# Forward pass of a mixed-attention transformer ending in a product-key expert layer

A Trainium2 kernel in Tile, and a series of changes to it. Each change is traced through the code, then its result is given.

The residual `self.x` stays in SBUF as [128, 8, 256] while convolution, attention, feed-forward and memory stages add to it; weights stream in a planned order and are split into high and low F32R parts, so that each product with them is three matmuls. The last stage fills `grid` with the expert pre-activations and then `expert_sums` runs 64 turns. The value rows of each turn are gathered by indirect DMA from the GpSimd queue into two `room()` tiles, which rotate over six slots (three of tag "v", one each of "xh", "xl" and "q"). `second` and `weights` build the scaled weights through the three `mmps` banks, and `add` accumulates 32 turns into a pair of PSUM banks that `finish` adds to the residual, which it normalises and stores. Data dependencies and slot releases order the engines, and `act` adds edges so that activation-table loads and their users follow code order.

## The inputs

The reference program's inputs, by name, type and shape:

~~~text
x: float32 [1, 256, 1024]
p: float32 [2, 1, 256, 256]
positions: int32 [1, 256]
mix_norm: float32 [2, 1024]
ffn_norm: float32 [2, 1024]
ffn_w_up: float32 [2, 1024, 5632]
ffn_conv_w: float32 [2, 3, 5632]
ffn_conv_b: float32 [2, 5632]
ffn_w_down: float32 [2, 2816, 1024]
ple_norm: float32 [2, 1024]
ple_w_gate: float32 [2, 1024, 1024]
ple_w_proj: float32 [2, 256, 1024]
hy_w_in: float32 [1, 1024, 2304]
hy_q_norm: float32 [1, 64]
hy_k_norm: float32 [1, 64]
hy_sinks: float32 [1, 8]
hy_conv_w: float32 [1, 3, 512]
hy_w_out: float32 [1, 1024, 1024]
gla_w_in: float32 [1, 1024, 3088]
gla_w_gate_up: float32 [1, 16, 512]
gla_gate_bias: float32 [1, 512]
gla_o_norm: float32 [1, 256]
gla_w_out: float32 [1, 1024, 1024]
mem_2: float32 [1, 256, 1024]
positions_2: int32 [1, 256]
norm_mix_g_2: float32 [1, 1024]
w_in_2: float32 [1, 1024, 4936]
da_lambda_2: float32 [1, 4, 64]
da_subln_g_2: float32 [1, 128]
w_branch_a_2: float32 [1, 512, 1024]
w_branch_b_2: float32 [1, 512, 1024]
gate_bias_2: float32 [1, 2048]
w_out_2: float32 [1, 1024, 1024]
norm_mem_g_2: float32 [1, 1024]
mem_kv_norm_g_2: float32 [1, 1024]
w_mem_q_2: float32 [1, 1024, 512]
w_mem_kv_2: float32 [1, 1024, 1024]
w_mem_o_2: float32 [1, 512, 1024]
norm_ffn_g_2: float32 [1, 1024]
peer_w_q_2: float32 [1, 1024, 1024]
peer_sub_keys_2: float32 [1, 8, 2, 128, 64]
peer_u_2: float32 [1, 16384, 1024]
peer_v_2: float32 [1, 16384, 1024]
final_norm_g_2: float32 [1024]
~~~

## The kernel

This version passes the check below. Parts that the changes do not touch are left out, as marked.

~~~python
import numpy as np
from contextlib import ExitStack
import concourse.bass as bass
from concourse import mybir
F32 = mybir.dt.float32
F32R = mybir.dt.float32r
BF16 = mybir.dt.bfloat16
I32 = mybir.dt.int32
U32 = mybir.dt.uint32
AF = mybir.ActivationFunctionType
OP = mybir.AluOpType
AX = mybir.AxisListType
PSUM = bass.MemoryType.PSUM
T = 256
AHEAD = 2
D = 1024
KD = 8
NFF = 22
NEG = -1.0e30
EPS = 1e-6
_SETS = {AF.Exp: 6, AF.Ln: 6, AF.Gelu: 10, AF.Sin: 9}
def _nblk(w, c0):
    return w[:, c0 : c0 + 128].reshape(8, 128, 128).transpose(1, 0, 2)
def _kblk(w, k):
    return w[k * 128 : (k + 1) * 128, :]
def _vblk(w, i):
    return w.reshape(8, 128, 512)[2 * i : 2 * i + 2].transpose(1, 0, 2)
def _n4blk(w, m):
    return w.reshape(4, 128, 8, 128)[:, :, 2 * m : 2 * m + 2].transpose(1, 2, 0, 3)
def _pair_heads(w, axis):
    order = [h * 64 + d for j in range(4) for h in (j, j + 4) for d in range(64)]
    return np.take(w, order, axis=axis)
# ... lines 33 to 39 left out
    def ffn(l):
        p = []
        for j in range(NFF):
            p += [("up", l, j), ("up", l, NFF + j)]
            if j >= 2:
                p += [("down", l, j - 2)]
        return p + [("down", l, NFF - 2), ("down", l, NFF - 1)]
# ... lines 47 to 140 left out
_SMALL = [
# ... lines 142 to 147 left out
_SOFF = {}
# ... lines 149 to 152 left out
NSMALL = _n
def _pack_small(inp):
    f = {k: np.asarray(v) for k, v in inp.items()}
    def cols(v):
        return v.reshape(-1, 128).T
    parts = {
# ... lines 159 to 164 left out
        "hyq": np.tile(f["hy_q_norm"][0], 2)[:, None], "hyk": np.tile(f["hy_k_norm"][0], 2)[:, None],
        "sinks": np.tile(f["hy_sinks"][0][None, :], (128, 1)),
# ... lines 167 to 175 left out
    parts["freq1"] = np.tile(i1, 4)[:, None]
    one = np.concatenate([i2, i2, np.zeros(48, np.float32)])
    parts["freq2"] = np.tile(one, 2)[:, None]
    return np.ascontiguousarray(np.concatenate([parts[k].astype(np.float32) for k, _ in _SMALL], axis=1))
_CONST = [("ident", 128), ("ones", 128), ("iota", 128)]
_CONST2 = [("ones64", 128), ("perm1", 128), ("perm2", 128), ("tri", 128), ("wmask", 256), ("gla", 7 * 128)]
def _constants():
# ... lines 183 to 186 left out
    c["iota"] = np.tile(i[None, :], (128, 1))
# ... lines 188 to 217 left out
    def fm(x):
        return np.ascontiguousarray(x.T.reshape(-1, 128, x.shape[0]).transpose(1, 0, 2).reshape(128, -1))
# ... lines 220 to 239 left out
class _Kernel:
    def __init__(self, ctx, tc, A, out, stop=None):
        self.ctx, self.tc, self.nc, self.A, self.out, self.stop = ctx, tc, tc.nc, A, out, stop
        self.uid = 0
        self.tasks, self.due = [], None
        self.plan, self.wi, self.raw, self.parted, self.wraw, self.whl = _weight_plan(), 0, [], [], [], []
        self.act_set, self.act_load, self.act_users = None, None, []
    def name(self, s):
        self.uid += 1
        return f"{s}_{self.uid}"
    def weight_pools(self, stack, raw_bufs, hl_bufs, side="left"):
        raw = stack.enter_context(self.tc.tile_pool(name=self.name("wraw"), bufs=raw_bufs, side=side))
        hl = stack.enter_context(self.tc.tile_pool(name=self.name("whl"), bufs=hl_bufs, side=side))
        self.wraw = self.wraw + [raw] * raw_bufs
        self.whl = self.whl + [hl] * hl_bufs
    def fetch(self):
        i = len(self.raw)
        raw = self.wraw[i % len(self.wraw)].tile([128, 1024], F32, tag="raw", name=self.name("raw"))
        self.nc.sync.dma_start(raw, self.A["wts"][i])
        self.raw.append(raw)
    def ahead(self, n):
        nc = self.nc
        for i in range(len(self.parted), min(self.wi + n, len(self.plan))):
# ... lines 263 to 265 left out
            hi = pool.tile([128, 1024], F32R, tag="whi", name=self.name("whi"))
            lo = pool.tile([128, 1024], F32R, tag="wlo", name=self.name("wlo"))
            self.split(hi, lo, self.raw[i])
            self.parted.append((hi, lo))
    def wblock(self, *key):
        i = self.wi
        assert self.plan[i] == key, (self.plan[i], key)
        self.ahead(1)
        self.wi += 1
        return self.parted[i]
    def start(self, gen):
        if next(gen, self) is not self:
            self.tasks.append(gen)
    def tick(self):
        for g in list(self.tasks):
            if next(g, self) is self:
                self.tasks.remove(g)
    def drain(self):
        while self.tasks:
            self.tick()
    def act(self, out, in_, func, **kw):
# ... lines 287 to 289 left out
        if group != self.act_set:
            ld = nc.scalar.add_instruction(
                mybir.InstLoadActFuncSet(name=nc.get_next_instruction_name(), act_func_set_id=group, ins=[], outs=[]))
            for name in self.act_users:
                tc.add_manual_dep(ld.ins, name, nosync, reason="tables in use")
            self.act_set, self.act_load, self.act_users = group, ld, []
        r = nc.scalar.activation(out, in_, func, **kw)
        tc.add_manual_dep(r.ins, self.act_load.ins.name, nosync, reason="tables loaded")
        self.act_users.append(r.ins.name)
        return r
    def mm3(self, ps, wh, wl, xh, xl, first, last):
        mm = self.nc.tensor.matmul
        mm(ps, lhsT=wh, rhs=xh, start=first, stop=False, skip_group_check=True)
        mm(ps, lhsT=wh, rhs=xl, start=False, stop=False, skip_group_check=True)
        mm(ps, lhsT=wl, rhs=xh, start=False, stop=last, skip_group_check=True)
    def mmps(self, shape=(128, 256), tag="mm"):
        return self.psum_mm.tile(list(shape), F32, tag=tag, name=self.name("mm"))
    def accps(self, shape=(128, 2, 256)):
        return self.psum_acc.tile(list(shape), F32, tag="acc", name=self.name("acc"))
# ... lines 309 to 333 left out
    def acc4(self):
        t = [self.accps() for _ in range(4)]
        return [t[n // 2][:, n % 2] for n in range(8)]
    def kblock(self, acc, xh, xl, first, last, *key):
        wh, wl = self.wblock(*key)
        for n in range(8):
            c = slice(n * 128, n * 128 + 128)
            self.mm3(acc[n], wh[:, c], wl[:, c], xh, xl, first and n % 2 == 0, last)
        self.ahead(AHEAD)
        self.tick()
    def split(self, hi, lo, x):
        self.nc.scalar.copy(hi, x)
        self.nc.vector.tensor_tensor(lo, x, hi, op=OP.subtract)
    def sm(self, key, j=0, w=1):
        o = _SOFF[key] + j
        return self.small[:, o : o + w]
    def sumsq(self, pool, x, n, ssq, eng=None):
        nc = self.nc
        sq = pool.tile([128, T], F32, tag="sq", name=self.name("sq")) if n else ssq
# ... lines 353 to 358 left out
    def rstd(self, out, ps, n):
        nc = self.nc
        self.act(out, ps, AF.Ln, scale=1.0 / n, bias=self.eps[: out.shape[0]])
        self.act(out, out, AF.Exp, scale=-0.5)
    def bcast_rstd(self, pool, ssq, ones, n, tag="rstd", out=None):
        ps = self.psum_sm.tile([128, T], F32, tag="sm", name=self.name("st"))
        self.nc.tensor.matmul(ps, lhsT=ones, rhs=ssq, start=True, stop=True)
        r = pool.tile([128, T], F32, tag=tag, name=self.name("rs")) if out is None else out
        self.rstd(r, ps, n)
        return r
    def col_rstd(self, pool, ssq):
        ps = self.accps((128, 2))
        for tt in range(2):
            self.nc.tensor.matmul(ps[:, tt : tt + 1], lhsT=ssq[:, tt * 128 : tt * 128 + 128],
                                  rhs=self.ones[:, 0:1], start=True, stop=True)
        r = pool.tile([128, 2], F32, tag="rcol", name=self.name("rc"))
        self.rstd(r, ps[:, 0:2], D)
        return r
    def prep_tile(self, x, n, gain, ssq, xh, xl, eng=None):
        nc = self.nc
        g = self.sm(gain, n) if isinstance(gain, str) else gain[:, n : n + 1]
        nc.scalar.activation(xh[:, n], x, AF.Copy, scale=g)
        nc.vector.scalar_tensor_tensor(xl[:, n], x, g, xh[:, n], op0=OP.mult, op1=OP.subtract)
        self.sumsq(self.tmp, x, n, ssq, eng)
    def parts(self, pool):
        return [pool.tile([128, KD, T], F32R, tag=t, name=self.name(t)) for t in ("xh", "xl")]
    def begin_norm(self, which=None):
        if which is not None:
            self.cur = which
        self.nrm = self.sets[self.cur]
        self.ssq = self.nrm.tile([128, T], F32, tag="ssq", name=self.name("ssq"))
        self.rs = self.nrm.tile([128, T], F32, tag="rstd", name=self.name("rs"))
        self.xh, self.xl = self.parts(self.nrm)
    def end_norm(self):
        self.due = self.nrm, self.ssq, self.rs
    def finish_norm(self):
        if self.due:
            pool, ssq, rs = self.due
            self.due = None
            self.bcast_rstd(pool, ssq, self.ones, D, out=rs)
    def residual(self, acc, gain):
        self.begin_norm()
        for n in range(8):
            self.nc.vector.tensor_tensor(self.x[:, n], self.x[:, n], acc[n], op=OP.add)
            self.prep_tile(self.x[:, n], n, gain, self.ssq, self.xh, self.xl)
        self.end_norm()
    def rope_tables(self, pool, cs, which, freq):
        nc = self.nc
        t = pool.tile([128, 4, T], F32, tag="rt", name=self.name("rt"))
# ... lines 408 to 421 left out
    def rope(self, pool, out, x, cs, perm):
# ... lines 423 to 425 left out
        u = pool.tile([128, T], F32, tag="ru", name=self.name("ru"))
        w = pool.tile([128, T], F32, tag="rw", name=self.name("rw"))
# ... lines 428 to 430 left out
    def softmax(self, pool, ps, nh, K, scale, sink=None, normalise=True):
        nc = self.nc
        st = pool.tile([128, 4, 4], F32, tag="sst", bufs=4, name=self.name("sst"))
# ... lines 434 to 442 left out
        e = pool.tile([128, 512], F32, tag="sme", bufs=4, name=self.name("sme"))
# ... lines 444 to 454 left out
    def transpose_bank(self, pool, blocks, tag="pT", t=None):
# ... lines 456 to 460 left out
        if t is None:
            t = pool.tile([128, 4, 128], F32, tag=tag, name=self.name("tp"))
# ... lines 463 to 481 left out
        def turn(b):
            tt, g, js = banks[b]
            blocks = [e[b][:, i, kt * 128 : kt * 128 + 128] for i in range(len(js)) for kt in range(tt + 1)]
            pT[b] = self.transpose_bank(p1, blocks, f"pT{b}")
# ... lines 486 to 504 left out
    def tok_major(self, pool, x, tag):
        t = self.transpose_bank(pool, [x[:, 0:128], x[:, 128:256]], tag)
        return t
    def run(self):
        nc, tc, ctx = self.nc, self.tc, self.ctx
        A = self.A
        cp = ctx.enter_context(tc.tile_pool(name="const", bufs=1))
        xp = ctx.enter_context(tc.tile_pool(name="xp", bufs=1))
        set_a = ctx.enter_context(tc.tile_pool(name="nrma", bufs=1))
        self.tmp = ctx.enter_context(tc.tile_pool(name="tmp", bufs=2))
        self.wstack = ctx.enter_context(ExitStack())
        self.weight_pools(self.wstack, 3, 3, "right")
        self.psum_acc = ctx.enter_context(tc.tile_pool(name="pacc", bufs=4, space=PSUM))
        self.psum_mm = ctx.enter_context(tc.tile_pool(name="pmm", bufs=3, space=PSUM))
        self.psum_sm = ctx.enter_context(tc.tile_pool(name="psm", bufs=1, space=PSUM))
        c1 = cp.tile([128, 384], F32, name="c1t")
        self.eps = cp.tile([128, 1], F32, name="epst")
        self.last = cp.tile([128, 16], F32, name="lastg")
        xin = A["x"].rearrange("p (k t) -> p k t", k=KD)
        self.x = xp.tile([128, KD, T], F32, name="xres")
        nc.vector.memset(self.eps, EPS)
        self.ident, self.ones, self.iota = c1[:, 0:128], c1[:, 128:256], c1[:, 256:384]
        with ExitStack() as s1:
            c2p = s1.enter_context(tc.tile_pool(name="const2", bufs=1))
            self.sets = [set_a, s1.enter_context(tc.tile_pool(name="nrmb", bufs=1))]
            self.small = c2p.tile([128, NSMALL], F32, name="small")
            self.weight_pools(s1, 3, 1)
            c2 = c2p.tile([128, 640 + 7 * 128 + 128], F32, name="c2t")
            self.pos = c2p.tile([128, 2, T], I32, name="post")
# ... lines 534 to 547 left out
            self.cs2 = c2p.tile([128, 2, T], F32, name="cs2t")
            self.pp = c2p.tile([128, KD, T], F32, name="pp")
# ... lines 550 to 577 left out
    def done(self, s):
        if self.stop == s:
            self.nc.sync.dma_start(self.out, self.x.rearrange("p k t -> p (k t)"))
            return True
        return False
    def hy_stage(self):
        nc, tc = self.nc, self.tc
        with tc.tile_pool(name="hy1", bufs=1) as p1, tc.tile_pool(name="hy2", bufs=2) as p2, \
                tc.tile_pool(name="hy4", bufs=4) as p4:
            q = p1.tile([128, 4, T], F32, name="hyq")
            k = p1.tile([128, T], F32, name="hyk")
            cs1 = p1.tile([128, 2, T], F32, name="cs1t")
            oh, ol = self.parts(self.sets[1 - self.cur])
            def qk(dst, ps, gain):
                t = p4.tile([128, T], F32, tag="qkt", name=self.name("qkt"))
                nc.vector.tensor_tensor(t, ps, self.rs, op=OP.mult)
                sq = p4.tile([128, T], F32, tag="qks", name=self.name("qks"))
# ... lines 595 to 600 left out
            def tables():
                self.rope_tables(p1, cs1, 0, "freq1")
                yield
                yield
                yield
                self.rope_tables(p1, self.cs2, 1, "freq2")
            def use(i, ps):
                if i == 0:
                    self.start(tables())
                self.start(qk(q[:, i - 1] if i else k, ps, self.sm("hyq" if i else "hyk")))
            self.nblocks(self.xh, self.xl, [("hy", "k")] + [("hy", "q", j) for j in range(4)], use)
            ps = self.nblock(self.xh, self.xl, "hy", "v")
            vt = p2.tile([128, T], F32, tag="vt", name=self.name("vt"))
            nc.vector.tensor_tensor(vt, ps, self.rs, op=OP.mult)
            cpad = [p1.tile([128, 2 + T], F32, name=f"cpad{i}") for i in range(2)]
            for c in cpad:
                nc.gpsimd.memset(c[:, 0:2], 0.0)
            def conv(j):
                cc = p2.tile([128, T], F32, tag="cc", name=self.name("cc"))
                nc.vector.tensor_tensor(cc, self.nblock(self.xh, self.xl, "hy", "cc", j), self.rs, op=OP.mult)
                cx = p2.tile([128, T], F32, tag="cx", name=self.name("cx"))
# ... lines 622 to 624 left out
                cv = p2.tile([128, T], F32, tag="cv", name=self.name("cv"))
# ... lines 626 to 629 left out
                cb = p2.tile([128, T], F32, tag="cb", name=self.name("cb"))
# ... lines 631 to 649 left out
    def ple_proj(self, pool, l):
        nc = self.nc
        p = pool.tile([128, 2, T], F32, tag="pin", name=self.name("pin"))
        ph = pool.tile([128, 2, T], F32R, tag="pinh", name=self.name("pinh"))
        pl = pool.tile([128, 2, T], F32R, tag="pinl", name=self.name("pinl"))
# ... lines 655 to 665 left out
    def ffn_stage(self, l, next_gain):
        nc, tc = self.nc, self.tc
        with tc.tile_pool(name="ff1", bufs=1) as p1, tc.tile_pool(name="ff2", bufs=4) as p2:
            pads = [p1.tile([128, 2 + T], F32, name=f"fpad{l}_{i}") for i in range(6)]
# ... lines 670 to 673 left out
            def down(last):
                nonlocal acc
                first = acc is None
                if first:
                    acc = self.acc4()
                j, fh, fl = pend.pop(0)
                self.kblock(acc, fh, fl, first, last, "down", l, j)
            cvs = {}
            def use(half, j, ps):
# ... lines 683 to 685 left out
                cv = p2.tile([128, T], F32, tag=f"cv{half}", name=self.name("fcv"))
# ... lines 687 to 693 left out
                ge = p2.tile([128, T], F32, tag="ge", name=self.name("ge"))
                self.act(ge, cvs[0], AF.Gelu)
                nc.gpsimd.tensor_tensor(ge, ge, cvs[1], op=OP.mult)
                fh = p2.tile([128, T], F32R, tag="fh", name=self.name("fh"))
                fl = p2.tile([128, T], F32R, tag="fl", name=self.name("fl"))
# ... lines 699 to 709 left out
    def ple_stage(self, l, next_gain):
        nc, tc = self.nc, self.tc
        with tc.tile_pool(name="pl2", bufs=3) as p2:
            xh, xl, rs = self.xh, self.xl, self.rs
            self.begin_norm(1 - self.cur)
            def use(n, ps):
                z = p2.tile([128, T], F32, tag="z", name=self.name("z"))
                nc.vector.tensor_tensor(z, ps, rs, op=OP.mult)
                self.sigmoid(z, z)
                nc.gpsimd.tensor_tensor(z, z, self.pp[:, n], op=OP.mult)
                nc.vector.tensor_tensor(self.x[:, n], self.x[:, n], z, op=OP.add)
                self.prep_tile(self.x[:, n], n, next_gain, self.ssq, self.xh, self.xl, nc.vector)
            self.nblocks(xh, xl, [("pleg", l, n) for n in range(8)], use)
            self.end_norm()
    def gla_stage(self):
        nc, tc = self.nc, self.tc
        with tc.tile_pool(name="gl1", bufs=1) as p1:
            xh, xl, rs = self.xh, self.xl, self.rs
            g = p1.tile([128, 4, T], F32, name="gcum")
            q = p1.tile([128, 4, T], F32, name="glaq")
            k = p1.tile([128, 4, T], F32, name="glak")
            v = p1.tile([128, 2, D], F32, name="glav")
            with tc.tile_pool(name="gl0", bufs=1) as p0, tc.tile_pool(name="gl02", bufs=2) as p02:
                def use(i, ps):
                    if i % 2 == 0:
                        nc.vector.scalar_tensor_tensor(q[:, i // 2], ps, 128.0 ** -0.5, rs, op0=OP.mult, op1=OP.mult)
                    else:
                        nc.vector.tensor_tensor(k[:, i // 2], ps, rs, op=OP.mult)
                    if i == 0:
                        self.start(self.gla_gate(p0, p02, g))
# ... lines 740 to 744 left out
            with tc.tile_pool(name="gl3", bufs=1) as p3, tc.tile_pool(name="gl2", bufs=2) as p2:
# ... lines 746 to 761 left out
                for j in range(8):
                    ps = self.nblock(xh, xl, "gla", "og", j)
                    z = p2.tile([128, T], F32, tag="oz", name=self.name("oz"))
                    e = p2.tile([128, T], F32, tag="oe", name=self.name("oe"))
# ... lines 766 to 775 left out
    def gla_gate(self, p1, p2, g):
        nc = self.nc
        xh, xl, rs = self.xh, self.xl, self.rs
        glr = p1.tile([128, 128], F32, name="glr")
        nc.scalar.dma_start(glr, self.A["glr"])
        gup = p1.tile([16, 512], F32, name="gup")
        nc.scalar.dma_start(gup, self.A["gup"])
        ggb = p1.tile([128, 512], F32, name="ggb")
        nc.scalar.dma_start(ggb, self.A["ggb"].broadcast_to([128, 512]))
        gh = p1.tile([128, 128], F32R, name="glrh")
        gl = p1.tile([128, 128], F32R, name="glrl")
# ... lines 787 to 791 left out
        low = p1.tile([16, T], F32, name="low")
        nc.vector.tensor_tensor(low, ps[0:16], rs[0:16], op=OP.mult)
        yield
        la = p1.tile([128, 2, 512], F32, name="la")
        for tt in range(2):
            pz = self.accps((128, 512))
            nc.tensor.matmul(pz, lhsT=low[:, tt * 128 : tt * 128 + 128], rhs=gup, start=True, stop=True)
            z = p2.tile([128, 512], F32, tag="gz", name=self.name("gz"))
            nc.vector.tensor_tensor(z, pz, ggb, op=OP.add)
            a = p2.tile([128, 512], F32, tag="ga", name=self.name("ga"))
# ... lines 802 to 808 left out
        for hp in range(2):
# ... lines 810 to 815 left out
            nc.scalar.copy(g[:, 2 * hp : 2 * hp + 2], pg)
    def mm3x(self, ps, xh, xl, wh, wl, first, last):
        mm = self.nc.tensor.matmul
        mm(ps, lhsT=xh, rhs=wh, start=first, stop=False, skip_group_check=True)
        mm(ps, lhsT=xh, rhs=wl, start=False, stop=False, skip_group_check=True)
        mm(ps, lhsT=xl, rhs=wh, start=False, stop=last, skip_group_check=True)
    def sigmoid(self, e, z, bias=None):
        nc = self.nc
        if bias is None:
            self.act(e, z, AF.Exp, scale=-1.0)
        else:
            self.act(e, z, AF.Exp, scale=-1.0, bias=bias)
        self.act(e, e, AF.Ln, bias=1.0)
        self.act(e, e, AF.Exp, scale=-1.0)
    def gla_scores(self, p1, p2, g, q, k, v, so, oh, ol):
        nc = self.nc
        sT = p1.tile([128, 2, 4, 128], F32, name="glas")
        nc.gpsimd.memset(sT, 0.0)
        ops = {}
        def prepare(level, half):
            gv = g.rearrange("p h (n a b) -> p (h n) a b", a=2, b=half)
            d = p2.tile([128, 4, T], F32, tag="gd", name=self.name("gd"))
# ... lines 838 to 843 left out
        def decayed(dq, dk):
            qt = p2.tile([128, 4, T], F32, tag="gq", bufs=3, name=self.name("gq"))
            kt = p2.tile([128, 4, T], F32, tag="gk", bufs=3, name=self.name("gk"))
            nc.vector.tensor_tensor(qt, q, dq, op=OP.mult)
            nc.gpsimd.tensor_tensor(kt, k, dk, op=OP.mult)
            return qt, kt
# ... lines 850 to 860 left out
        for t in range(8):
# ... lines 862 to 867 left out
            if t == 6:
                eg = p2.tile([128, 4, T], F32, tag="gd", name=self.name("geg"))
                self.act(eg, g, AF.Exp)
                d = p2.tile([128, 4, T], F32, tag="gd", name=self.name("gde"))
# ... lines 872 to 877 left out
        kT = p2.tile([128, 2, 4, 128], F32, tag="gk", bufs=3, name=self.name("gkT"))
# ... lines 879 to 885 left out
        st = [p1.tile([128, 4, T], F32, name=f"glast{c}") for c in range(3)]
# ... lines 887 to 902 left out
        def norm(h, o, ssq):
            r = self.bcast_rstd(p1, ssq, self.ones, 256, "ors")
            for i in range(2):
                m = 2 * h + i
                nc.vector.scalar_tensor_tensor(o[:, i], o[:, i], self.sm("onorm", i), r, op0=OP.mult, op1=OP.mult)
                nc.gpsimd.tensor_tensor(o[:, i], o[:, i], so[:, m], op=OP.mult)
                self.split(oh[:, m], ol[:, m], o[:, i])
        todo = None
        for h in range(4):
# ... lines 912 to 922 left out
            o = p2.tile([128, 2, T], F32, tag="oo", name=self.name("oo"))
            nc.scalar.copy(o, ps)
            sq = [p2.tile([128, T], F32, tag=t, name=self.name("os")) for t in ("oz", "oe")]
            for i in range(2):
                nc.scalar.activation(sq[i], ps[:, i], AF.Square)
            nc.gpsimd.tensor_tensor(sq[0], sq[0], sq[1], op=OP.add)
            while self.og_done <= 2 * h - 1:
# ... lines 930 to 937 left out
    def mix_stage(self):
        nc, tc = self.nc, self.tc
        with tc.tile_pool(name="mx1", bufs=1) as p1, tc.tile_pool(name="mx2", bufs=2) as p2:
            xh, xl, rs = self.xh, self.xl, self.rs
            def rot(dst):
                def step(i, ps):
                    self.start(turned(dst, ps))
                return step
            def turned(dst, ps):
                t = p2.tile([128, T], F32, tag="rot", bufs=3, name=self.name("rot"))
                nc.vector.tensor_tensor(t, ps, rs, op=OP.mult)
                yield
                self.rope(p2, dst, t, self.cs2, self.perm2)
            lt = p1.tile([128, 4, 64], F32, name="lam")
            nc.scalar.dma_start(lt, self.A["lam"].broadcast_to([128, 256]).rearrange("p (a b) -> p a b", a=4))
            lw = p1.tile([128, 2, 64], F32, name="lamw")
            ls = p1.tile([128, 4], F32, name="lams")
# ... lines 955 to 963 left out
            nb = p1.tile([128, 16], F32, name="nb")
            nc.vector.tensor_scalar(nb, self.sm("gbias", 0, 16), -1.0, None, op0=OP.mult)
            iw32 = p1.tile([128, 64], F32, name="iw32")
            nc.scalar.dma_start(iw32, self.A["ixw"])
            iwh = p1.tile([128, 64], F32R, name="iwh")
            iwl = p1.tile([128, 64], F32R, name="iwl")
            self.split(iwh, iwl, iw32)
            ki = p1.tile([128, T], F32, name="ki")
            qi = p1.tile([128, 4, T], F32, tag="qi", name="qi")
            self.nblocks(xh, xl, [("mix", "ixk")] + [("mix", "ixq", j) for j in range(4)],
                         lambda i, ps: self.start(turned(qi[:, i - 1] if i else ki, ps)))
            rcol = self.col_rstd(p1, self.ssq)
            iw = p1.tile([128, 2, 8], F32, name="iw")
            ps = self.accps((128, T))
            for kk in range(KD):
                c = slice(kk * 8, kk * 8 + 8)
                self.mm3(ps[0:8], iwh[:, c], iwl[:, c], xh[:, kk], xl[:, kk], kk == 0, kk == KD - 1)
            iwt = p1.tile([8, T], F32, name="iwt")
            nc.vector.tensor_tensor(iwt, ps[0:8], rs[0:8], op=OP.mult)
            ps = self.accps((128, 2, 8))
            for tt in range(2):
                nc.tensor.transpose(ps[:, tt], iwt[:, tt * 128 : tt * 128 + 128], self.ident[0:8, 0:8])
            nc.scalar.copy(iw, ps)
            amask = [p1.tile([128, 128 * (tt + 1)], F32, name=f"amask{tt}") for tt in range(2)]
            kd = p1.tile([128, T], F32, name="dsk")
            qd = p1.tile([128, 4, T], F32, name="dsq")
            self.start(turned(kd, self.nblock(xh, xl, "mix", "dsk")))
            ps = self.nblock(xh, xl, "mix", "dsv")
            vt = p2.tile([128, T], F32, tag="vt", bufs=1, name=self.name("dsvt"))
# ... lines 993 to 998 left out
            ka = p1.tile([128, 4, T], F32, name="dak")
            qa = p1.tile([128, 4, T], F32, name="daq")
# ... lines 1001 to 1003 left out
            va = p1.tile([128, 2, 512], F32, name="dav")
# ... lines 1005 to 1021 left out
            gate = [p1.tile([128, 8, T], F32, name="gatea"), self.pp]
            for n in range(16):
                ps = self.nblock(xh, xl, "mix", "gate", n)
                z = p2.tile([128, T], F32, tag="rot", bufs=3, name=self.name("mgz"))
# ... lines 1026 to 1032 left out
            for m in range(4):
                wa = self.wblock("wa", m)
                wb = self.wblock("wb", m)
                for i in range(2):
# ... lines 1037 to 1042 left out
                    ma = p2.tile([128, T], F32, tag="ru", name=self.name("ma"))
                    mb = p2.tile([128, T], F32, tag="rw", name=self.name("mb"))
# ... lines 1045 to 1047 left out
                    mh = p2.tile([128, T], F32R, tag=f"mh{i}", name=self.name("mh"))
                    ml = p2.tile([128, T], F32R, tag=f"ml{i}", name=self.name("ml"))
                    self.split(mh, ml, ma)
                    pend.append((n, mh, ml))
                if m == 3:
                    self.mem_prep(p2)
                for _ in range(2 if m else 0):
                    n, mh, ml = pend.pop(0)
                    if acc is None:
# ... lines 1057 to 1061 left out
    def indexer(self, p1, p2, qi, ki, iw, amask):
        nc = self.nc
        sc = [p1.tile([128, 128 * (tt + 1)], F32, name=f"ixs{tt}") for tt in range(2)]
        m8 = p1.tile([128, 16, 8], F32, name="ixm")
# ... lines 1066 to 1068 left out
        def bank(tt, jj, g):
            K = 128 * (tt + 1)
            t, rows = slice(tt * 128, tt * 128 + 128), slice(64 * g, 64 * g + 64)
            ps = self.accps()
            r = p2.tile([128, 2, 256], F32, tag="ixr", name=self.name("ixr"))
            for i in range(2):
                nc.tensor.matmul(ps[:, i, :K], lhsT=qi[rows, 2 * jj + i, t], rhs=ki[rows, :K], start=True, stop=True)
            nc.scalar.activation(r[:, :, :K], ps[:, :, :K], AF.Relu)
            for i in range(2):
# ... lines 1078 to 1095 left out
    def diff_attention(self, p1, pool, q, k, v, nlam, g08, oh, ol):
# ... lines 1097 to 1099 left out
        def scores(b):
# ... lines 1101 to 1103 left out
            for i, h in enumerate(heads):
                nc.tensor.matmul(ps[:, i], lhsT=q[rows, h, tt * 128 : tt * 128 + 128], rhs=k[rows, h, :K],
                                 start=True, stop=True)
            nc.vector.tensor_tensor(ps[:, :, K - 128 :], ps[:, :, K - 128 :],
                                    self.cmask.unsqueeze(1).broadcast_to([128, n, 128]), op=OP.add)
            e[b] = self.softmax(pool, ps, n, K, 0.125, normalise=False)
        def combine(b):
            n = len(banks[b][1])
            (e0, r0), (e1, r1) = e[b], e[b + 1]
            nc.vector.tensor_scalar(r1, r1, nlam, None, op0=OP.mult)
            for i in range(n):
                nc.vector.tensor_scalar(e0[:, i], e0[:, i], r0[:, i : i + 1], None, op0=OP.mult)
                nc.vector.scalar_tensor_tensor(e0[:, i], e1[:, i], r1[:, i : i + 1], e0[:, i],
                                               op0=OP.mult, op1=OP.add)
        room = p1.tile([128, 8, 128], F32, tag="qi", name="aTroom")
        def turn(b):
            tt, heads, _ = banks[b]
            blocks = [e[b][0][:, i, kt * 128 : kt * 128 + 128] for i in range(len(heads)) for kt in range(tt + 1)]
            aT[b] = self.transpose_bank(p1, blocks, "aT4", None if b == 4 else room[:, 2 * b : 2 * b + 4])
        def values(h):
            ps = self.accps((128, T))
            c = slice(h * 128, h * 128 + 128)
            nc.tensor.matmul(ps[:, 0:128], lhsT=v[:, 0, c], rhs=aT[0][:, h], start=True, stop=True,
                             skip_group_check=True)
            p = aT[2 + 2 * (h // 2)]
            for kt in range(2):
                nc.tensor.matmul(ps[:, 128:256], lhsT=v[:, kt, c], rhs=p[:, 2 * (h % 2) + kt], start=kt == 0,
                                 stop=kt == 1, skip_group_check=True)
            o = pool.tile([128, T], F32, tag="ru", name=self.name("dao"))
            nc.scalar.copy(o, ps)
            sq = pool.tile([128, T], F32, tag="rw", name=self.name("dasq"))
            nc.scalar.activation(sq, ps, AF.Square)
            return h, o, sq
        def norm(h, o, sq):
            r = self.bcast_rstd(pool, sq, self.ones, 128, "dars")
            nc.vector.scalar_tensor_tensor(o, o, g08, r, op0=OP.mult, op1=OP.mult)
            self.split(oh[:, h], ol[:, h], o)
# ... lines 1141 to 1154 left out
    def mem_prep(self, pool):
        other = self.sets[1 - self.cur]
        mh, ml = self.parts(other)
        mss = other.tile([128, T], F32, tag="ssq", name="memss")
        src = self.A["mem"].rearrange("p (k t) -> p k t", k=KD)
        for n in range(KD):
            m = pool.tile([128, T], F32, tag="rot", bufs=3, name=self.name("mem"))
            self.nc.sync.dma_start(m, src[:, n])
            self.prep_tile(m, n, "memkv", mss, mh, ml)
        self.mem_parts = mh, ml, mss
    def mem_stage(self):
        nc, tc = self.nc, self.tc
        with tc.tile_pool(name="me1", bufs=1) as p1, tc.tile_pool(name="me2", bufs=2) as p2:
            xh, xl, rs = self.xh, self.xl, self.rs
            mh, ml, mss = self.mem_parts
            q = p1.tile([128, 4, T], F32, name="memq")
            k = p1.tile([128, 4, T], F32, name="memk")
            for j in range(4):
                ps = self.nblock(mh, ml, "memk", j)
                if j == 0:
                    mrs = self.bcast_rstd(p1, mss, self.ones, D, "memrs")
                    mcol = self.col_rstd(p1, mss)
                nc.vector.tensor_tensor(k[:, j], ps, mrs, op=OP.mult)
            self.nblocks(xh, xl, [("memq", j) for j in range(4)],
                         lambda j, ps: nc.vector.tensor_tensor(q[:, j], ps, rs, op=OP.mult))
            v = p1.tile([128, 2, 512], F32, name="memv")
            banks = [(hp, tt) for hp in range(2) for tt in range(2)]
            e, PT = {}, {}
            def attend():
                for t in range(6):
                    if t < 4:
                        hp, tt = banks[t]
                        ps = self.accps()
                        for i in range(2):
                            h = 2 * hp + i
                            nc.tensor.matmul(ps[:, i], lhsT=q[:, h, tt * 128 : tt * 128 + 128], rhs=k[:, h],
                                             start=True, stop=True)
                        e[hp, tt], _ = self.softmax(p2, ps, 2, 256, 128.0 ** -0.5)
# ... lines 1193 to 1212 left out
            oh = p1.tile([128, 4, T], F32R, name="memoh")
            ol = p1.tile([128, 4, T], F32R, name="memol")
            for h in range(4):
                po = self.mmps()
                for tt in range(2):
                    for kt in range(2):
                        nc.tensor.matmul(po[:, tt * 128 : tt * 128 + 128], lhsT=v[:, kt, h * 128 : h * 128 + 128],
                                         rhs=PT[h // 2, tt][:, 2 * (h % 2) + kt], start=kt == 0, stop=kt == 1,
                                         skip_group_check=True)
                self.split(oh[:, h], ol[:, h], po)
            acc = self.acc4()
# ... lines 1224 to 1226 left out
    def peer_stage(self):
        nc, tc = self.nc, self.tc
        with ExitStack() as s:
            big = s.enter_context(tc.tile_pool(name="pbig", bufs=1))
            grid = big.tile([128, T, 128], F32, name="grid")
            p2 = s.enter_context(tc.tile_pool(name="pe2", bufs=2))
            p1 = s.enter_context(tc.tile_pool(name="pe1", bufs=1))
            xh, xl = self.xh, self.xl
            rs = self.rs
            q = p1.tile([128, KD, T], F32, tag="q", name="peerq")
            def use(h, ps):
                nc.vector.tensor_tensor(q[:, h], ps, rs, op=OP.mult)
            self.nblocks(xh, xl, [("peerq", h) for h in range(8)], use)
            xd = tc.dram_tile([128, KD * T], F32, name="xspill")
            nc.scalar.dma_start(xd, self.x.rearrange("p k t -> p (k t)"))
            tok = self.x[:, 5:8].rearrange("p a b -> p (a b)").rearrange("p (t c s) -> p t c s", t=2, c=3)
            slot = p1.tile([128, 2, T], F32, name="slotT")
            idx = p1.tile([128, T], U32, name="idxT")
            jrow = p1.tile([128, 2, 128], BF16, name="jrow")
            def routes():
                left = None
                for h in range(8):
                    left = yield from self.routing(p2, h, q[:, h], tok, left)
                left()
                yield from self.gates(p2, tok, slot, idx, jrow)
            self.start(routes())
            self.nblocks(xh, xl, [("u", i) for i in range(128)], lambda i, ps: nc.scalar.copy(grid[:, :, i], ps))
            assert not self.tasks
            self.wstack.close()
            nc.scalar.dma_start(self.x.rearrange("p k t -> p (k t)"), xd)
            self.expert_sums(s, p1, grid, slot, idx, jrow)
    def expert_sums(self, s, p1, grid, slot, idx, jrow):
        nc, tc = self.nc, self.tc
        pv = s.enter_context(tc.tile_pool(name="pv", bufs=3, side="right"))
        po = s.enter_context(tc.tile_pool(name="poj", bufs=2, side="right"))
        pools = [(pv, "v")] * 3 + [(self.nrm, "xh"), (self.nrm, "xl"), (p1, "q")]
        pw = s.enter_context(tc.tile_pool(name="pw", bufs=1, side="right"))
        idb = pw.tile([128, 128], BF16, name="idb")
        nc.scalar.copy(idb, self.ident)
        ip = pw.tile([128, 1], F32, name="ip")
        io = po.tile([128, 128], F32, tag="junk", name="io")
        nc.vector.tensor_tensor(io, self.ident, self.iota, op=OP.mult)
        nc.vector.tensor_reduce(ip, io, axis=AX.X, op=OP.add)
        strips = [pw.tile([128, 4, 63], F32, name=f"strip{i}") for i in range(3)]
        for t in strips:
            nc.gpsimd.memset(t, 0.0)
        rs4 = self.rs.rearrange("p (t c r) -> p t c r", t=2, c=4)
# ... lines 1274 to 1276 left out
        def room():
            nonlocal taken
            pool, tag = pools[taken % 6]
            taken += 1
            return pool.tile([128, 2, D], F32, tag=tag, name=self.name("vrow"))
        def load(n):
            tt, r = divmod(n, 32)
            rows[n] = []
            for c in range(4):
                if c % 2 == 0:
                    v = room()
                t = 128 * tt + 32 * c + r
                nc.gpsimd.indirect_dma_start(v[:, c % 2], None, self.A["pv"],
                                             bass.IndirectOffsetOnAxis(ap=idx[:, t : t + 1], axis=0))
                rows[n].append(v[:, c % 2])
        def second(n):
            tt, r = divmod(n, 32)
            ps = self.mmps((128, 4, 128))
            for c in range(4):
                k = 32 * c + r
                nc.tensor.matmul(ps[:, c], lhsT=idb[:, k : k + 1].broadcast_to([128, 128]), rhs=jrow[:, tt],
                                 start=True, stop=True)
            oj = onehot[n] = po.tile([128, 4, 128], F32, tag="oj", name=self.name("oj"))
            nc.vector.tensor_scalar(oj, ps, ip, None, op0=OP.is_equal)
        def weights(n):
            tt, r = divmod(n, 32)
            oj = onehot.pop(n)
            ps = self.mmps((128, 4, 128))
            a = pw.tile([128, 4], F32, tag="a4", bufs=3, name=self.name("a4"))
            for c in range(4):
                t = 128 * tt + 32 * c + r
                nc.tensor.matmul(ps[:, c], lhsT=oj[:, c], rhs=grid[:, t], start=True, stop=True)
                junk = po.tile([128, 128], F32, tag="junk", name=self.name("junk"))
                nc.vector.scalar_tensor_tensor(junk, self.iota, slot[:, 0, t : t + 1], ps[:, c], op0=OP.is_equal,
                                               op1=OP.mult, accum_out=a[:, c : c + 1])
            nc.vector.tensor_tensor(a, a, rs4[:, tt, :, r], op=OP.mult)
            self.act(a, a, AF.Gelu)
            nc.vector.tensor_tensor(strips[n % 3][:, :, 31], a, gate4[:, tt, :, r], op=OP.mult)
        def add(n, acc):
            r = n % 32
            v = rows.pop(n)
            for hf in range(2):
                for c in range(4):
                    nc.tensor.matmul(acc[hf][32 * c : 32 * c + 32], lhsT=strips[n % 3][:, c, 31 - r : 63 - r],
                                     rhs=v[c][:, hf * 512 : hf * 512 + 512], start=r == 0, stop=r == 31,
                                     skip_group_check=True)
# ... lines 1323 to 1327 left out
        for n in range(64):
            if n + 3 < 64:
# ... lines 1330 to 1337 left out
            if n == 31:
                first = acc
            if n == 33:
                self.finish(room()[:, 0], 0, first)
        self.finish(room()[:, 0], 1, acc)
    def finish(self, y, tt, acc):
        nc = self.nc
        t = slice(tt * 128, tt * 128 + 128)
        gain = self.last[:, 8:16]
        nc.scalar.copy(y[:, 0:512], acc[0])
        nc.vector.tensor_copy(y[:, 512:], acc[1])
        for b in range(2):
            ps = self.accps((128, 4, 128))
            for i in range(4):
                nc.tensor.transpose(ps[:, i], y[:, (4 * b + i) * 128 : (4 * b + i) * 128 + 128], self.ident)
            nc.vector.tensor_tensor(self.x[:, 4 * b : 4 * b + 4, t], self.x[:, 4 * b : 4 * b + 4, t], ps, op=OP.add)
        ps = self.psum_sm.tile([128, 128], F32, tag="sm", name=self.name("st"))
        yv = y.rearrange("p (k t) -> p k t", k=KD)
        for b in range(2):
            nc.scalar.activation(yv[:, 4 * b : 4 * b + 4], self.x[:, 4 * b : 4 * b + 4, t], AF.Square)
            for i in range(4):
                n = 4 * b + i
                nc.tensor.matmul(ps, lhsT=self.ones, rhs=yv[:, n], start=n == 0, stop=n == 7)
        rs = self.nrm.tile([128, T], F32, tag="ssq", name=self.name("rs"))[:, 0:128]
        self.rstd(rs, ps, D)
        outv = self.out.rearrange("p (k t) -> p k t", k=KD)
        for n in range(8):
            nc.vector.scalar_tensor_tensor(yv[:, n], self.x[:, n, t], gain[:, n : n + 1], rs, op0=OP.mult, op1=OP.mult)
            if n % 4 == 3:
                nc.sync.dma_start(outv[:, n - 3 : n + 1, t], yv[:, n - 3 : n + 1])
    def routing(self, p2, h, q, tok, left):
# ... lines 1369 to 1372 left out
        keys = p2.tile([128, 128], F32, tag="keys", name=self.name("keys"))
        nc.scalar.dma_start(keys, self.A["keys"][:, h * 128 : h * 128 + 128])
        ps = [self.accps((128, 2, 128)) for _ in range(2)]
        for c, tt in pairs:
            rows = slice(64 * c, 64 * c + 64)
            nc.tensor.matmul(ps[c][:, tt], lhsT=q[rows, tt * 128 : tt * 128 + 128], rhs=keys[rows], start=True, stop=True)
        if left:
            left()
        sc = self.x[:, 0:2].rearrange("p c (t k) -> p c t k", t=2)
        for c in range(2):
            nc.scalar.copy(sc[:, c], ps[c])
        st = p2.tile([128, 2, 2, 16], F32, tag="rst", bufs=1, name=self.name("rst"))
        it = p2.tile([128, 2, 2, 16], U32, tag="rit", bufs=1, name=self.name("rit"))
        itf = p2.tile([128, 2, 2, 16], F32, tag="ritf", bufs=1, name=self.name("ritf"))
# ... lines 1387 to 1399 left out
        for tt in range(2):
            nc.gpsimd.tensor_tensor(cand[:, tt].rearrange("p (a b) -> p a b", a=16),
                                    st[:, 0, tt].unsqueeze(2).broadcast_to([128, 16, 16]),
                                    st[:, 1, tt].unsqueeze(1).broadcast_to([128, 16, 16]), op=OP.add)
        yield
        for c, tt in pairs:
# ... lines 1406 to 1409 left out
        pos = p2.tile([128, 2, 16], U32, tag="pos", bufs=1, name=self.name("pos"))
# ... lines 1411 to 1422 left out
        pij = p2.tile([128, 2, 2, 16], U32, tag="pij", bufs=1, name=self.name("pij"))
        pf = p2.tile([128, 2, 2, 16], F32, tag="pf", bufs=1, name=self.name("pf"))
# ... lines 1425 to 1427 left out
        yield
        io = self.iota[:, 0:16].unsqueeze(1).broadcast_to([128, 16, 16])
        eq = self.x[:, 0:4].rearrange("p n (a b) -> p n a b", a=16)
        for n, (c, tt) in enumerate(pairs):
            v.tensor_tensor(eq[:, n], pf[:, c, tt].unsqueeze(2).broadcast_to([128, 16, 16]), io, op=OP.is_equal)
            nc.gpsimd.tensor_tensor(eq[:, n], eq[:, n], itf[:, c, tt].unsqueeze(1).broadcast_to([128, 16, 16]),
                                    op=OP.mult)
        yield
        def last():
            for n, (c, tt) in enumerate(pairs):
                v.tensor_reduce(tok[:, tt, c, hs], eq[:, n], axis=AX.X, op=OP.add)
        return last
    def gates(self, p2, tok, slot, idx, jrow):
        nc = self.nc
        for tt in range(2):
            gt = tok[:, tt, 2]
            gv = gt.rearrange("p (h k) -> p h k", h=8)
            mx = p2.tile([128, 8], F32, tag="gmx", name=self.name("gmx"))
            nc.vector.tensor_copy(mx, gv[:, :, 0])
            nc.vector.tensor_tensor(gv, gv, mx.unsqueeze(2).broadcast_to([128, 8, 16]), op=OP.subtract)
            self.act(gt, gt, AF.Exp)
            sm = p2.tile([128, 8], F32, tag="gsm", name=self.name("gsm"))
            nc.vector.tensor_reduce(sm, gv, axis=AX.X, op=OP.add)
            nc.vector.reciprocal(sm, sm)
            nc.vector.tensor_tensor(gv, gv, sm.unsqueeze(2).broadcast_to([128, 8, 16]), op=OP.mult)
            nc.scalar.copy(jrow[:, tt], tok[:, tt, 1])
            nc.vector.scalar_tensor_tensor(tok[:, tt, 1], tok[:, tt, 0], 128.0, tok[:, tt, 1], op0=OP.mult, op1=OP.add)
            ps = self.accps((128, 4, 128))
            for c in range(3):
                nc.tensor.transpose(ps[:, c], tok[:, tt, c], self.ident)
            t = slice(tt * 128, tt * 128 + 128)
            nc.scalar.copy(slot[:, 0, t], ps[:, 0])
            nc.vector.tensor_copy(idx[:, t], ps[:, 1])
            nc.scalar.copy(slot[:, 1, t], ps[:, 2])
            yield
def build(tc, A, out, stop=None):
    with ExitStack() as ctx:
        _Kernel(ctx, tc, A, out, stop).run()
def kernel(**inputs):
# ... lines 1467 to 1472 left out
    for name, a in packed.items():
        arrays[f"in_{name}"] = a
        A[name] = nc.dram_tensor(f"in_{name}", a.shape, mybir.dt.from_np(a.dtype), kind="ExternalInput").ap()
    out = nc.dram_tensor("out_0", (128, 2048), F32, kind="ExternalOutput").ap()
# ... lines 1477 to 1482 left out
~~~

## The check

Each version is built for the chip and then run in the instruction-level simulator with its race detector on. The run must end, and the outputs must be finite and agree with the reference within bounds. A version can fail by a data race (a PSUM bank conflict among them), a semaphore race, a deadlock, NaN or inf, wrong values, a read of memory that it has not written, or a refusal by the build. The simulator fills memory that was never written with NaN and refuses most reads of bytes that still belong to an earlier tile. Tile gives a tile its slot at its first write; tiles of one tag take their slots in the order in which the code first writes them, while other ready work may be reordered; a deadlock over slots is found when the kernel is built.

## Change 1, to the kernel above

~~~diff
--- before.py
+++ after.py
@@ -1274,6 +1274,7 @@
         gate4 = slot[:, 1].rearrange("p (t c r) -> p t c r", t=2, c=4)
         rows, onehot = {}, {}
         taken = 0
+        keep = tc.keep_in_program_order
         def room():
             nonlocal taken
             pool, tag = pools[taken % 6]
@@ -1294,8 +1295,8 @@
             ps = self.mmps((128, 4, 128))
             for c in range(4):
                 k = 32 * c + r
-                nc.tensor.matmul(ps[:, c], lhsT=idb[:, k : k + 1].broadcast_to([128, 128]), rhs=jrow[:, tt],
-                                 start=True, stop=True)
+                keep(nc.tensor.matmul(ps[:, c], lhsT=idb[:, k : k + 1].broadcast_to([128, 128]), rhs=jrow[:, tt],
+                                      start=True, stop=True))
             oj = onehot[n] = po.tile([128, 4, 128], F32, tag="oj", name=self.name("oj"))
             nc.vector.tensor_scalar(oj, ps, ip, None, op0=OP.is_equal)
         def weights(n):
@@ -1304,8 +1305,9 @@
             ps = self.mmps((128, 4, 128))
             a = pw.tile([128, 4], F32, tag="a4", bufs=3, name=self.name("a4"))
             for c in range(4):
+                keep(nc.tensor.matmul(ps[:, c], lhsT=oj[:, c], rhs=grid[:, 128 * tt + 32 * c + r], start=True, stop=True))
+            for c in range(4):
                 t = 128 * tt + 32 * c + r
-                nc.tensor.matmul(ps[:, c], lhsT=oj[:, c], rhs=grid[:, t], start=True, stop=True)
                 junk = po.tile([128, 128], F32, tag="junk", name=self.name("junk"))
                 nc.vector.scalar_tensor_tensor(junk, self.iota, slot[:, 0, t : t + 1], ps[:, c], op0=OP.is_equal,
                                                op1=OP.mult, accum_out=a[:, c : c + 1])
@@ -1317,15 +1319,17 @@
             v = rows.pop(n)
             for hf in range(2):
                 for c in range(4):
-                    nc.tensor.matmul(acc[hf][32 * c : 32 * c + 32], lhsT=strips[n % 3][:, c, 31 - r : 63 - r],
-                                     rhs=v[c][:, hf * 512 : hf * 512 + 512], start=r == 0, stop=r == 31,
-                                     skip_group_check=True)
+                    keep(nc.tensor.matmul(acc[hf][32 * c : 32 * c + 32], lhsT=strips[n % 3][:, c, 31 - r : 63 - r],
+                                          rhs=v[c][:, hf * 512 : hf * 512 + 512], start=r == 0, stop=r == 31,
+                                          skip_group_check=True))
         for n in range(3):
             load(n)
         second(0)
         second(1)
         weights(0)
         for n in range(64):
+            if n == 31:
+                y = room()[:, 0]
             if n + 3 < 64:
                 load(n + 3)
             if n + 2 < 64:
@@ -1337,34 +1341,35 @@
             add(n, acc)
             if n == 31:
                 first = acc
-            if n == 33:
-                self.finish(room()[:, 0], 0, first)
-        self.finish(room()[:, 0], 1, acc)
-    def finish(self, y, tt, acc):
+            if n == 32:
+                self.finish(lambda: pw.tile([128, 4, 128], F32, tag="fin", name=self.name("fin")), 0, first)
+        self.finish(lambda: room().rearrange("p a (k t) -> p (a k) t", t=128)[:, 0:4], 1, acc)
+    def finish(self, half, tt, acc):
         nc = self.nc
         t = slice(tt * 128, tt * 128 + 128)
         gain = self.last[:, 8:16]
-        nc.scalar.copy(y[:, 0:512], acc[0])
-        nc.vector.tensor_copy(y[:, 512:], acc[1])
         for b in range(2):
+            y = half()
+            (nc.scalar.copy if b == 0 else nc.vector.tensor_copy)(y, acc[b].rearrange("p (k t) -> p k t", k=4))
             ps = self.accps((128, 4, 128))
             for i in range(4):
-                nc.tensor.transpose(ps[:, i], y[:, (4 * b + i) * 128 : (4 * b + i) * 128 + 128], self.ident)
+                nc.tensor.transpose(ps[:, i], y[:, i], self.ident)
             nc.vector.tensor_tensor(self.x[:, 4 * b : 4 * b + 4, t], self.x[:, 4 * b : 4 * b + 4, t], ps, op=OP.add)
         ps = self.psum_sm.tile([128, 128], F32, tag="sm", name=self.name("st"))
-        yv = y.rearrange("p (k t) -> p k t", k=KD)
         for b in range(2):
-            nc.scalar.activation(yv[:, 4 * b : 4 * b + 4], self.x[:, 4 * b : 4 * b + 4, t], AF.Square)
+            y = half()
+            nc.scalar.activation(y, self.x[:, 4 * b : 4 * b + 4, t], AF.Square)
             for i in range(4):
-                n = 4 * b + i
-                nc.tensor.matmul(ps, lhsT=self.ones, rhs=yv[:, n], start=n == 0, stop=n == 7)
+                nc.tensor.matmul(ps, lhsT=self.ones, rhs=y[:, i], start=b == i == 0, stop=b == 1 and i == 3)
         rs = self.nrm.tile([128, T], F32, tag="ssq", name=self.name("rs"))[:, 0:128]
         self.rstd(rs, ps, D)
         outv = self.out.rearrange("p (k t) -> p k t", k=KD)
-        for n in range(8):
-            nc.vector.scalar_tensor_tensor(yv[:, n], self.x[:, n, t], gain[:, n : n + 1], rs, op0=OP.mult, op1=OP.mult)
-            if n % 4 == 3:
-                nc.sync.dma_start(outv[:, n - 3 : n + 1, t], yv[:, n - 3 : n + 1])
+        for b in range(2):
+            y = half()
+            for i in range(4):
+                n = 4 * b + i
+                nc.vector.scalar_tensor_tensor(y[:, i], self.x[:, n, t], gain[:, n : n + 1], rs, op0=OP.mult, op1=OP.mult)
+            nc.sync.dma_start(outv[:, 4 * b : 4 * b + 4, t], y)
     def routing(self, p2, h, q, tok, left):
         nc = self.nc
         v = nc.vector
~~~

The matmuls of second, weights and add go through keep, weights issues its four matmuls first, a y is taken at n == 31, and finish works in half-size tiles, "fin" from n == 32. Two things are to be checked: whether every slot that the finish at n == 32 waits for is freed without a kept matmul behind it, and whether pw has space for "fin".

The `finish` at n == 32 reads `first`, which the matmuls of `add(31)`, written before it, complete. Its six `half()` tiles share one "fin" slot, since `pw` has bufs=1. The two copies are released by `finish`'s own transposes, the two squares by its own matmuls into "sm", and the two outputs by its DMAs. Of the four "acc" slots, two hold `first` and two the pair begun at n == 32; each copy frees a bank of `first` for `ps`. "sm" and "ssq" were last used by earlier code. The `y` taken at n == 31 is never written and holds nothing. The kept matmuls that follow `finish` wait for it, and it waits for none of them.

`self.wstack.close()` frees 3 x 4,096 + 3 x 8,192 = 36,864 bytes per partition on the right side. There `pv` takes 24,576, `po` 2 x (2,048 + 512) = 5,120, and `pw` 256 + 32 + 3 x 1,024 + 3 x 32 + 2,048 = 5,504. The sum is 35,200, and the left pools already stood beside 36,864, so "fin" has space.

Verdict: it passes the check.

Result: the version passed the check.

## Change 2, to the kernel above

~~~diff
--- before.py
+++ after.py
@@ -1274,6 +1274,7 @@
         gate4 = slot[:, 1].rearrange("p (t c r) -> p t c r", t=2, c=4)
         rows, onehot = {}, {}
         taken = 0
+        keep = tc.keep_in_program_order
         def room():
             nonlocal taken
             pool, tag = pools[taken % 6]
@@ -1294,8 +1295,8 @@
             ps = self.mmps((128, 4, 128))
             for c in range(4):
                 k = 32 * c + r
-                nc.tensor.matmul(ps[:, c], lhsT=idb[:, k : k + 1].broadcast_to([128, 128]), rhs=jrow[:, tt],
-                                 start=True, stop=True)
+                keep(nc.tensor.matmul(ps[:, c], lhsT=idb[:, k : k + 1].broadcast_to([128, 128]), rhs=jrow[:, tt],
+                                      start=True, stop=True))
             oj = onehot[n] = po.tile([128, 4, 128], F32, tag="oj", name=self.name("oj"))
             nc.vector.tensor_scalar(oj, ps, ip, None, op0=OP.is_equal)
         def weights(n):
@@ -1304,8 +1305,9 @@
             ps = self.mmps((128, 4, 128))
             a = pw.tile([128, 4], F32, tag="a4", bufs=3, name=self.name("a4"))
             for c in range(4):
+                keep(nc.tensor.matmul(ps[:, c], lhsT=oj[:, c], rhs=grid[:, 128 * tt + 32 * c + r], start=True, stop=True))
+            for c in range(4):
                 t = 128 * tt + 32 * c + r
-                nc.tensor.matmul(ps[:, c], lhsT=oj[:, c], rhs=grid[:, t], start=True, stop=True)
                 junk = po.tile([128, 128], F32, tag="junk", name=self.name("junk"))
                 nc.vector.scalar_tensor_tensor(junk, self.iota, slot[:, 0, t : t + 1], ps[:, c], op0=OP.is_equal,
                                                op1=OP.mult, accum_out=a[:, c : c + 1])
~~~

The matmuls of second and weights go through keep, and weights issues its four matmuls before the four reductions that read them. Two things are to be checked: whether the room() tile that finish writes at n == 33 gets its slot without waiting on a kept matmul that must follow finish, and whether the mmps slots are freed in the order in which second and weights first write them.

After `load(36)`, `taken` is 74, and 74 % 6 = 2 gives `finish` a "v" tile. The three "v" slots then hold the first tile of `load(34)` and both tiles of `load(36)`. The first of these is released by `add(34)`, which is written after `finish` but is not kept.

`add(34)` needs its rows and `strips[1]`. `weights(0)` before the loop gives `weights` a lead of one turn, so `weights(34)` stands before `finish`, and its Gelu precedes the Ln of `rstd` in the table order of `act`. The kept `second(36)` and `weights(35)` must follow the transposes of `finish`, but `add(34)` reads nothing of theirs and may go ahead. The slot is freed.

`mmps` has three slots. A tile of `second` is released by its `tensor_scalar`, one of `weights` by its four reductions. Those need "oj", "junk" and "a4" slots that earlier calls free. Kept order and first-write order are both code order, so every wait on a bank points to earlier work.

Verdict: it passes the check.

Result: the version passed the check.

## Change 3, on top of change 1

~~~diff
--- before.py
+++ after.py
@@ -1295,8 +1295,8 @@
             ps = self.mmps((128, 4, 128))
             for c in range(4):
                 k = 32 * c + r
-                keep(nc.tensor.matmul(ps[:, c], lhsT=idb[:, k : k + 1].broadcast_to([128, 128]), rhs=jrow[:, tt],
-                                      start=True, stop=True))
+                nc.tensor.matmul(ps[:, c], lhsT=idb[:, k : k + 1].broadcast_to([128, 128]), rhs=jrow[:, tt],
+                                 start=True, stop=True)
             oj = onehot[n] = po.tile([128, 4, 128], F32, tag="oj", name=self.name("oj"))
             nc.vector.tensor_scalar(oj, ps, ip, None, op0=OP.is_equal)
         def weights(n):
@@ -1328,8 +1328,6 @@
         second(1)
         weights(0)
         for n in range(64):
-            if n == 31:
-                y = room()[:, 0]
             if n + 3 < 64:
                 load(n + 3)
             if n + 2 < 64:
~~~

The matmuls of second no longer go through keep, while those of weights and add still do, and the unused room() at n == 31 goes. Two things are to be checked: whether second's free matmuls and weights' kept ones can take the three mmps slots in code order without a cycle, and whether the shifted rotation of pools leaves every load a slot that an earlier add releases.

`psum_mm` has three slots, and each call of `second` or `weights` takes one. First writes follow code order, beginning `second(0)`, `second(1)`, `weights(0)`. A free matmul of `second` therefore waits at most for the tile three places earlier, which its `tensor_scalar` or its four reductions release. The `tensor_scalar` of `second(n)` needs one of two "oj" slots, freed by `weights(n - 2)`, and `weights(0)` already stands ahead of `second(2)`. A kept `weights` waits for `second` calls written before it; none of those waits for a kept matmul written later. All edges point backwards, so there is no cycle.

Without the extra `room()`, `load(m)` takes places 2m and 2m + 1 of the rotation. Modulo 6 these are the places of `load(m - 3)`, and "v" gets three tiles in every six, matching its three slots. From `load(3)` on, the holder is thus read by `add(m - 3)`, whose rows were loaded before. The `finish` at n == 32 uses "fin" and takes no place. After `load(63)` the last `finish` takes places 128 to 133, whose holders belong to loads 61 to 63, all read by adds written earlier.

Verdict: it passes the check.

Result: the version passed the check.

## Change 4, on top of change 1

~~~diff
--- before.py
+++ after.py
@@ -1328,8 +1328,6 @@
         second(1)
         weights(0)
         for n in range(64):
-            if n == 31:
-                y = room()[:, 0]
             if n + 3 < 64:
                 load(n + 3)
             if n + 2 < 64:
~~~

The room() call at n == 31, whose y nothing uses, is removed, so taken is one lower for every later load and the last finish. Two things are to be checked: whether each later load finds its pools slot freed by an add that does not depend on it, and whether the six room() tiles of the last finish get slots after the final add calls.

Each `load` calls `room()` twice and nothing else in the loop calls it, because the `finish` at n == 32 uses "fin". So `load(m)` takes places 2m and 2m + 1 of a rotation of six, the places of `load(m - 3)`. "v" appears three times in six and has bufs=3; "xh", "xl" and "q" appear once and have one slot each. From `load(3)` on, the holder is released by the matmuls of `add(m - 3)`. Those are kept behind earlier Tensor work, including the matmuls of `finish` once m - 3 exceeds 32, but that `finish` needs only work written before it: `add(31)`, the free "fin", "ssq" and PSUM slots, and, in the table order of `act`, the Gelu calls up to `weights(33)`. They read the rows of `load(m - 3)` and never those of `load(m)`. Each load waits only backwards.

After `load(63)`, `taken` is 128. The six `half()` calls get places 2, 3, 4, 5, 0 and 1: "v", "xh", "xl", "q", "v", "v". Their holders are the two tiles each of loads 61, 62 and 63. `add(61)` to `add(63)` are all written before this `finish` and need nothing from it, so all six slots come free.

Verdict: it passes the check.

Result: the version passed the check.

## Change 5, on top of change 2

~~~diff
--- before.py
+++ after.py
@@ -1319,9 +1319,9 @@
             v = rows.pop(n)
             for hf in range(2):
                 for c in range(4):
-                    nc.tensor.matmul(acc[hf][32 * c : 32 * c + 32], lhsT=strips[n % 3][:, c, 31 - r : 63 - r],
-                                     rhs=v[c][:, hf * 512 : hf * 512 + 512], start=r == 0, stop=r == 31,
-                                     skip_group_check=True)
+                    keep(nc.tensor.matmul(acc[hf][32 * c : 32 * c + 32], lhsT=strips[n % 3][:, c, 31 - r : 63 - r],
+                                          rhs=v[c][:, hf * 512 : hf * 512 + 512], start=r == 0, stop=r == 31,
+                                          skip_group_check=True))
         for n in range(3):
             load(n)
         second(0)
~~~

The accumulating matmuls of add now go through keep too, beside those of second and weights. Two things are to be checked: whether the room() tile that finish writes at n == 33 gets its slot without waiting on a kept add matmul that must itself follow finish's matmuls, and whether each kept add finds its load's rows and its strips[n % 3] ready without depending on later kept work.

`load(0)` to `load(36)` raise `taken` to 74 before `finish` runs at n == 33, and 74 % 6 = 2 gives it a tile of tag "v", bufs=3. The tiles of `load(33)` went to `load(36)` after `add(33)`. So the three slots hold the first tile of `load(34)` and both tiles of `load(36)`. They are released by `add(34)` and `add(36)`, both written after `finish`.

`nc.scalar.copy(y[:, 0:512], acc[0])` is the first write of `y` and waits for one of these slots. The transposes of `finish` read `y`, so they wait for that copy. `add(34)` is now kept, so it may not start before those earlier transposes on its engine. Its matmuls are the readers that would release the first slot. The circle is closed: copy, `add(34)`, transposes, copy. `load(37)` stands behind it too, since the single "xh" slot holds the second tile of `load(34)`.

The inputs are not what is missing: the rows of `load(34)` have arrived, and `weights(34)`, one turn ahead, fills `strips[1]` from work written before `finish`. Order alone blocks `add(34)`, and the build cannot place the copy.

Verdict: it deadlocks.

Result: the version deadlocked.

~~~text
DeadlockException: Deadlock detected!
Tile vrow_2865_18473 (needed by I-18474, InstTensorCopy from kernel.py::1349) is waiting for a slot of tag 'v' of pool 'pv' (bufs=3); all of that tag's slots are held by vrow_2833_18333, vrow_2855_18427, vrow_2856_18434.
Tile vrow_2870_18513 (needed by I-18516, InstDMACopy from kernel.py::1290) is waiting for a slot of tag 'xh' of pool 'nrma' (bufs=1); all of that tag's slots are held by vrow_2834_18340.
Tile vrow_2871_18520 (needed by I-18523, InstDMACopy from kernel.py::1290) is waiting for a slot of tag 'xl' of pool 'nrma' (bufs=1); all of that tag's slots are held by vrow_2843_18379.
Tile vrow_2880_18560 (needed by I-18563, InstDMACopy from kernel.py::1290) is waiting for a slot of tag 'q' of pool 'pe1' (bufs=1); all of that tag's slots are held by vrow_2844_18386.
[cut]
~~~

## Change 6, on top of change 4

~~~diff
--- before.py
+++ after.py
@@ -1305,9 +1305,8 @@
             ps = self.mmps((128, 4, 128))
             a = pw.tile([128, 4], F32, tag="a4", bufs=3, name=self.name("a4"))
             for c in range(4):
-                keep(nc.tensor.matmul(ps[:, c], lhsT=oj[:, c], rhs=grid[:, 128 * tt + 32 * c + r], start=True, stop=True))
-            for c in range(4):
                 t = 128 * tt + 32 * c + r
+                nc.tensor.matmul(ps[:, c], lhsT=oj[:, c], rhs=grid[:, t], start=True, stop=True)
                 junk = po.tile([128, 128], F32, tag="junk", name=self.name("junk"))
                 nc.vector.scalar_tensor_tensor(junk, self.iota, slot[:, 0, t : t + 1], ps[:, c], op0=OP.is_equal,
                                                op1=OP.mult, accum_out=a[:, c : c + 1])
~~~

The matmuls of weights no longer go through keep and again alternate with the reductions that read them, while second and add stay kept. Two things are to be checked: whether weights' free matmuls can take their mmps slots in code order between kept calls of second and add without a cycle, and whether each matmul into ps[:, c] is ordered against the vector reads of that bank.

`second(0)`, `second(1)` and `weights(0)` begin the code order in which the three `mmps` slots are first written. A free `weights` matmul needs a slot released by the vector reads of the tile three places earlier, and `oj` from a `second` written before it. Between its four matmuls stand reductions, which need one of two "junk" slots and one of three "a4" slots. The "a4" slot is freed by the strip product of the call three earlier. Where that product's Gelu follows the `finish` at n == 32, it waits for the Exp there, which needs only that `finish` and work written before it. A kept `second` or `add` waits for the `weights` matmuls written before it, and none of these waits for it. There is no cycle.

`ps` is [128, 4, 128] F32, 2,048 bytes per partition, one bank. Dependency tracking serialises any two accesses by two engines to one bank of a tensor, so the matmul into `ps[:, c + 1]` and the read of `ps[:, c]` never overlap. The PSUM page of the Trainium skill says a starting matmul clears the bank's written-bits, not its data. Each column block is one start-and-stop matmul, so no sum is lost.

Verdict: it passes the check.

Result: the version passed the check.

## Change 7, to the kernel above

~~~diff
--- before.py
+++ after.py
@@ -1274,6 +1274,7 @@
         gate4 = slot[:, 1].rearrange("p (t c r) -> p t c r", t=2, c=4)
         rows, onehot = {}, {}
         taken = 0
+        keep = tc.keep_in_program_order
         def room():
             nonlocal taken
             pool, tag = pools[taken % 6]
@@ -1304,8 +1305,9 @@
             ps = self.mmps((128, 4, 128))
             a = pw.tile([128, 4], F32, tag="a4", bufs=3, name=self.name("a4"))
             for c in range(4):
+                keep(nc.tensor.matmul(ps[:, c], lhsT=oj[:, c], rhs=grid[:, 128 * tt + 32 * c + r], start=True, stop=True))
+            for c in range(4):
                 t = 128 * tt + 32 * c + r
-                nc.tensor.matmul(ps[:, c], lhsT=oj[:, c], rhs=grid[:, t], start=True, stop=True)
                 junk = po.tile([128, 128], F32, tag="junk", name=self.name("junk"))
                 nc.vector.scalar_tensor_tensor(junk, self.iota, slot[:, 0, t : t + 1], ps[:, c], op0=OP.is_equal,
                                                op1=OP.mult, accum_out=a[:, c : c + 1])
@@ -1326,6 +1328,8 @@
         second(1)
         weights(0)
         for n in range(64):
+            if n == 31:
+                y = room()[:, 0]
             if n + 3 < 64:
                 load(n + 3)
             if n + 2 < 64:
~~~

The matmuls of weights go through keep and are issued before their four reductions, and an extra room(), never written, is taken at n == 31. Two things are to be checked: whether the tile that finish then takes from pools at n == 33 gets its slot without waiting on kept weights matmuls that must follow finish, and whether the unwritten y holds no slot of its tag.

The extra `room()` takes place 68 of the rotation, so loads 34, 35 and 36 take places 69 to 74, and the `finish` at n == 33 takes 75. 75 % 6 = 3 is "xh", with one slot, held by the first tile of `load(34)`. Its reader is `add(34)`, which is not kept. `weights(0)` before the loop puts `weights` one turn ahead, so the kept matmuls of `weights(34)` stand before `finish`. Its Gelu also precedes the Ln of `finish` in the table order of `act`. `weights(35)` fills `strips[2]`, while `add(34)` reads `strips[1]`. So `add(34)` can run ahead of `weights(35)` and of `finish` and free "xh".

A tile gets its slot at its first write, and `y` has none. The "v" tiles that are written are places 66 and 67 from `load(33)`, 72 from `load(35)`, and 73 and 74 from `load(36)`. Place 72 follows the tile of `load(31)`, released by `add(31)`; 73 and 74 follow those of `load(33)`, released by `add(33)`. All three slots stay in use, and `y` holds none.

Verdict: it passes the check.

Result: the version passed the check.
